# A change to a kernel

A Trainium2 kernel in raw Bass. Each change is traced through the code before it is run; then its result is given, and at the end why.

## The inputs

From the reference program:

~~~python
D_MODEL = 1024
BATCH = 1
SEQ = 256
DEPTH = 2
GRID_W = 64
CTX_LEN = 256
RMS_EPS = 1e-6
N_MOD = 9
FFN_HIDDEN = 2816
GM_GROUPS = 4
GM_WIDTH = 512
GM_CHUNK = 128
DN_HEADS = 4
DN_HEAD_DIM = 128
DN_WIDTH = DN_HEADS * DN_HEAD_DIM
DN_CONV = 5
DN_CHUNK = 64
MLA_HEADS = 8
MLA_NOPE = 64
MLA_ROPE = 32
MLA_QK = MLA_NOPE + MLA_ROPE
MLA_V = 64
MLA_WIDTH = MLA_HEADS * MLA_V
MLA_Q_LORA = 384
MLA_KV_LORA = 256
Q_BLOCK = 128
ROPE_BASE = 10000.0
N_BRANCH = 3
IN_SPLITS = (2 * GM_WIDTH, 3 * DN_WIDTH, DN_WIDTH, 4 * DN_HEADS, MLA_Q_LORA, MLA_KV_LORA + MLA_ROPE, N_BRANCH * D_MODEL)
IN_WIDTH = sum(IN_SPLITS)
kernel_name = 'hybrid_gmlp_deltanet_mla_prefix_dit'
_drawn_inputs = setup_inputs
def setup_inputs(seed: int = 0) -> dict:
    key = jax.random.key(seed)
    keys = iter(jax.random.split(key, 48))
    f32 = jnp.float32
    L, D = DEPTH, D_MODEL
    def nrm(shape, scale):
        return jax.random.normal(next(keys), shape, f32) * scale
    def gain(shape):
        return 1.0 + 0.05 * jax.random.normal(next(keys), shape, f32)
    dt = jnp.exp(jax.random.uniform(next(keys), (L, 2, DN_HEADS), f32, math.log(1e-3), math.log(1e-1)))
    a_log = jnp.log(jax.random.uniform(next(keys), (L, 2, DN_HEADS), f32, 1.0, 16.0))
    return {
        'x': nrm((BATCH, SEQ, D), 1.0),
        'c': nrm((BATCH, D), 1.0),
        'ctx': nrm((BATCH, CTX_LEN, D), 1.0),
        'c_ctx': nrm((D,), 1.0),
        'ada_w': nrm((L, D, N_MOD * D), D ** -0.5),
        'ada_b': nrm((L, N_MOD * D), 0.02),
        'ffn1_norm': gain((L, D)),
        'ffn1_w_gu': nrm((L, D, 2 * FFN_HIDDEN), D ** -0.5),
        'ffn1_w_down': nrm((L, FFN_HIDDEN, D), FFN_HIDDEN ** -0.5),
        'mix_norm': gain((L, D)),
        'w_in': nrm((L, D, IN_WIDTH), D ** -0.5),
        'gm_ln': gain((L, GM_WIDTH)),
        'gm_ws': nrm((L, GM_GROUPS, GM_CHUNK, GM_CHUNK), GM_CHUNK ** -0.5),
        'gm_bs': 1.0 + nrm((L, GM_GROUPS, GM_CHUNK), 0.1),
        'dn_conv': nrm((L, DN_CONV, 3 * DN_WIDTH), DN_CONV ** -0.5),
        'dn_a_log': a_log,
        'dn_dt_bias': jnp.log(jnp.expm1(dt)),
        'dn_out_norm': gain((L, DN_HEAD_DIM)),
        'mla_q_norm': gain((L, MLA_Q_LORA)),
        'mla_w_uq': nrm((L, MLA_Q_LORA, MLA_HEADS * MLA_QK), MLA_Q_LORA ** -0.5),
        'mla_kv_norm': gain((L, MLA_KV_LORA)),
        'mla_w_ukv': nrm((L, MLA_KV_LORA, MLA_HEADS * (MLA_NOPE + MLA_V)), MLA_KV_LORA ** -0.5),
        'mla_qk_norm_q': gain((L, MLA_QK)),
        'mla_qk_norm_k': gain((L, MLA_QK)),
        'w_branch_gm': nrm((L, GM_WIDTH, D), GM_WIDTH ** -0.5),
        'w_branch_dn': nrm((L, DN_WIDTH, D), DN_WIDTH ** -0.5),
        'w_branch_mla': nrm((L, MLA_WIDTH, D), MLA_WIDTH ** -0.5),
        'w_out': nrm((L, D, D), D ** -0.5),
        'ffn2_norm': gain((L, D)),
        'ffn2_w_gu': nrm((L, D, 2 * FFN_HIDDEN), D ** -0.5),
        'ffn2_w_down': nrm((L, FFN_HIDDEN, D), FFN_HIDDEN ** -0.5),
    }
def setup_inputs(seed=0):
    import zlib
    import numpy as np
    out = dict(_drawn_inputs(seed))
    spreads = {}
    factors = {'gm_ln': 3.185,
     'dn_out_norm': 3.54,
     'mla_q_norm': 8.0,
     'mla_kv_norm': 7.604,
     'mla_qk_norm_q': 8.0,
     'mla_qk_norm_k': 8.0}
    for name, (base, spread) in spreads.items():
        noise = np.random.default_rng([zlib.crc32(name.encode()), seed]).standard_normal(out[name].shape)
        drawn = base * np.exp(spread * noise) if base else spread * noise
        out[name] = jnp.asarray(drawn.astype(out[name].dtype))
    for name, factor in factors.items():
        out[name] = (out[name] * factor).astype(out[name].dtype)
    return out
~~~

## The kernel

This version passes the check below. Parts that the changes do not touch are left out, as marked.

~~~python
from contextlib import ExitStack
import numpy as np
import concourse.bass as bass
from concourse import mybir
F32 = mybir.dt.float32
F32R = mybir.dt.float32r
ACT = mybir.ActivationFunctionType
ALU = mybir.AluOpType
AX = mybir.AxisListType
P = 128
D = 1024
DC = D // P
SEQ = 256
CTX = 256
T = SEQ + CTX
DEPTH = 2
# ... lines 17 to 21 left out
HEADS = 4
MH = 8
NOPE = 64
ROPE = 32
QK = NOPE + ROPE
# ... lines 27 to 29 left out
BLOCK = P // 2
LEVELS = 6
UNIT = 256
# ... lines 33 to 59 left out
    def put(name, a, rows=slice(0, P)):
# ... lines 61 to 146 left out
        last = np.zeros((D, UNIT), np.float32)
# ... lines 148 to 181 left out
        def put(name, a, rows=slice(0, P)):
# ... lines 183 to 189 left out
        for what in "qk":
# ... lines 191 to 253 left out
        nt = 4 if l + 1 < DEPTH else 2
# ... lines 255 to 297 left out
def backbone(nc, wts, par_d, cst_d, mod_d, x_d, c_d, out_d):
    number, owner, counts = product_owners()
    split_before = np.cumsum([0] + [k != "raw" for k in KINDS]).tolist()
    with ExitStack() as ctx:
        def sb(name, shape, dt=F32):
            return ctx.enter_context(nc.sbuf_tensor(name, shape, dt))
        def sem(name):
            return ctx.enter_context(nc.semaphore(name))
# ... lines 306 to 312 left out
        rt = sb("rt", [P, 2, T])
# ... lines 314 to 317 left out
        ada_turned = sb("ada_turned", [P, 256])
# ... lines 319 to 331 left out
        ya, yb, yc = at("ya", 36, 4), at("yb", 40, 4), at("yc", 44, 4)
        m_hi = at("m_hi", 0, DC, F32R)
        m_lo = at("m_lo", DC, DC, F32R)
        def view(at, n, w=T):
            return work[:, at * T:at * T + n * w].rearrange("p (n w) -> p n w", w=w)
# ... lines 337 to 351 left out
        cos_q, sin_q, cos_k, sin_k = [ada_turned[:, a:a + 2 * ROPE].rearrange("p (t c) -> p t c", c=ROPE)
                                      for a in (0, 64, 128, 192)]
        kk = view(9, MH)
        qq = view(9 + MH, MH)
        vm = view(25, 4)
        pr = view(29, 4)
        prT = view(33, 2)
        qT = view(0, 4)
        kT = view(4, 4)
        ktok = view(8, 4)
        vtok = view(12, 4)
        S = view(16, 2)
# ... lines 364 to 375 stand in the diff
        convin = work[:, CONV:CONV + 3 * 520].rearrange("p (n s w) -> p n s w", n=3, s=2)
        sig = view(16, 6)
        macc = view(22, 2)
# ... lines 379 to 381 left out
        qk_sq = view(22, 4)
        o_sq = view(0, 4)
        gab = small[:, 0:64].rearrange("p (t c) -> p t c", c=16)
        g = small[:, 64:96].rearrange("p (t c) -> p t c", c=8)
        beta = small[:, 96:128].rearrange("p (t c) -> p t c", c=8)
        t1 = small[:, 128:160].rearrange("p (t c) -> p t c", c=8)
        expa = small[:, 160:168]
        gam, egam, kds, eL = [small[:, a:a + 32].rearrange("p (d t c) -> p d t c", d=2, t=4)
# ... lines 390 to 398 left out
        bank = [ctx.enter_context(nc.psum_tensor(f"bank{i}", [P, 512], F32)) for i in range(8)]
        def C(name, rows=slice(0, P)):
            at, n = CST[name]
            return cst[rows, at:at + n]
# ... lines 403 to 407 left out
        def heads(ap):
            return ap.rearrange("p (h c) -> p h c", h=HEADS)
# ... lines 410 to 470 left out
        def sem2(name):
            return [sem(f"{name}{d}") for d in range(2)]
        gamma_summed = sem("gamma_summed")
        gamma_read = sem("gamma_read")
        gamma_ready = sem("gamma_ready")
        factors_ready = sem("factors_ready")
        corners_zeroed = sem("corners_zeroed")
        decay_made, decay_masked = sem2("decay_made"), sem2("decay_masked")
        decay_exp, gain_exp, gain_ready = sem2("decay_exp"), sem2("gain_exp"), sem2("gain_ready")
# ... lines 480 to 490 stand in the diff
        m_rest_ready = sem("m_rest_ready")
        yb_ready = sem("yb_ready")
        eps_ready = sem("eps_ready")
# ... lines 494 to 498 left out
        class Steps:
# ... lines 500 to 505 left out
            def wait(self, n=None):
                self.eng.wait_ge(self.s, self.n if n is None else n)
        def unit_plan():
            plan, n, m = {}, 0, 0
            def add(key, k):
# ... lines 511 to 514 left out
            for l in range(DEPTH):
# ... lines 516 to 521 left out
                add((l, "norm", 2), 2)
# ... lines 523 to 530 left out
        def halves(nt):
            return [(0, slice(0, SEQ)), (1, slice(SEQ, T))][:nt // SEQ]
        def count_after(q, who):
            return counts[who][q + 1]
        def wait_drained(eng, key):
            q = number[key] if isinstance(key, tuple) else key
            eng.wait_ge(drained[owner[q]], count_after(q, owner[q]))
        def wait_product(eng, key):
            eng.wait_ge(product_made, number[key] + 1)
        def bank_of(key):
# ... lines 541 to 546 stand in the diff
        def outs_before(l, j, d):
            return sum(ORDER[d][b] < width(a) // P for a in range(l + 1) for b in range(4 if a < l else j))
        block = ctx.enter_context(nc.Block())
        def half_source(slot, part):
            at = slot * PANEL + part * HALF
            return ring[:, at:at + HALF]
        class Splits:
            def __init__(self, one):
                self.one, self.n = one, 0
            def next(self, count=1):
                for _ in range(count):
# ... lines 558 to 564 left out
            def upto(self, n):
# ... lines 566 to 568 left out
        def _(sp):
# ... lines 570 to 586 left out
        def _(pool):
# ... lines 588 to 590 left out
            for l in range(DEPTH):
# ... lines 592 to 595 left out
                pool.memset(T_full[:, :, :], 0.0).then_inc(corners_zeroed, 1)
                for j in range(4):
                    it = l * 4 + j
                    for n in range(1, LEVELS):
                        for d in range(2):
                            if n == 1:
                                pool.wait_ge(mt_ready[d], it + 1)
                                for ready in beside_ready:
                                    pool.wait_ge(ready, it)
                            elif n > 2:
                                pool.wait_ge(y_made[d], it * LEVELS + n - 2)
                            mask = C("level")[:, n * BLOCK:(n + 1) * BLOCK].unsqueeze(1).to_broadcast([P, HEADS, BLOCK])
                            pool.tensor_tensor(level[:, d, n % 2, :, :], mt[:, d, :, :], mask,
                                               ALU.mult).then_inc(level_ready[d], 1)
                    for d in range(2):
                        rows = BEFORE[d]
                        factor = beta[rows, ORDER[d][j], 4 * d:4 * d + 4].unsqueeze(2).to_broadcast([BLOCK, HEADS, BLOCK])
                        pool.wait_ge(kk_read[d], it + 1)
                        for ready in level_ready:
# ... lines 615 to 621 stand in the diff
            step = Steps(act, act_step)
            def round_panel(n, sb):
                for part in range(2):
                    b = 2 * sb + part
# ... lines 626 to 629 left out
                    act.activation(w_hi[:, b % HALVES, :], half_source(n % RING, part), ACT.Copy).then_inc(weights_rounded, 1)
            splits = Splits(round_panel)
            def square(key, k, src, rows=slice(0, P), w=T, buf=sq):
                n, m, _ = units[key]
# ... lines 634 to 636 left out
                act.activation(buf[rows, m % 4, 0:w], src, ACT.Square).then_inc(squares, 1)
            def root(key, size, w=T, rows=slice(0, P)):
# ... lines 639 to 642 left out
                act.activation(rt[rows, n % 2, 0:w], bank[4 + n % 2][rows, 0:w], ACT.Sqrt, bias=eps[rows, :],
                               scale=1.0 / size).then_inc(roots, 1)
            def norm(l, i, w, h_key):
                n, m, _ = units[(l, "norm", i)]
# ... lines 647 to 692 left out
            for l in range(DEPTH):
                w = width(l)
                nt = w // P
# ... lines 696 to 720 left out
                def latent_root(n, dst, tiles, size):
                    act.wait_ge(latent_summed, 2 * l + n + 1)
                    act.activation(dst[:, 0:tiles], bank[7][:, 4 * n:4 * n + tiles], ACT.Sqrt, bias=eps[:, :],
                                   scale=1.0 / size).then_inc(latent_rooted, 1)
# ... lines 725 to 791 left out
                for i in range(nt * MH + 2):
                    if i < nt * MH:
# ... lines 794 to 799 left out
                        t, hd = divmod(i, MH)
                        act.activation(pr[:, s, keys], bank[S_BANKS[s]][:, keys], ACT.Exp,
                                       scale=q_root[:, t, hd:hd + 1], bias=nb[:, s:s + 1],
# ... lines 803 to 818 left out
                def conv_in(c):
# ... lines 820 to 827 left out
                    act.activation(acc[:, c % 4, :], bank_of(key)[:, :], ACT.Copy,
                                   scale=par_of("conv", 5 * c + 2, 5 * c + 3))
# ... lines 830 to 838 left out
                def tok_copy(i):
                    act.wait_ge(tokens_turned, 8 * l + i + 1)
                    dst = (vtok if i < 4 else ktok)[:, :, (i % 4) * P:(i % 4 + 1) * P]
                    act.activation(dst, bank[6][:, :].rearrange("p (t c) -> p t c", t=4),
                                   ACT.Copy).then_inc(tokens_kept, 1)
# ... lines 844 to 869 left out
                    tok_copy(i)
                def scaled_heads(dst, src, factor):
                    for hd in range(HEADS):
# ... lines 873 to 922 stand in the diff
                    square((l, "o", i), 0, yb[:, i, 0:w], w=w, buf=o_sq)
                for i in range(4):
                    if i == 2:
# ... lines 926 to 928 left out
                for b, y in ((0, ya), (2, yc)):
                    act.activation(y_hi[b][:, :, 0:w], y[:, :, 0:w], ACT.Copy).then_inc(y_rounded, 1)
                for pair in range(DC // 2):
                    h0 = pair * 9
                    for b in range(3):
# ... lines 934 to 941 left out
                        if pair == 0 and b == 1:
                            act.wait_ge(yb_ready, l + 1)
                            act.activation(y_hi[1][:, :, 0:w], yb[:, :, 0:w], ACT.Copy).then_inc(y_rounded, 1)
                    for b in range(3):
                        splits.past((l, "merge"), h0 + 6 + b)
                    for c in range(2):
                        act.wait_ge(m_added, DC * l + 2 * pair + c + 1)
                        act.activation(m_hi[:, 2 * pair + c, 0:w], macc[:, c, 0:w], ACT.Copy).then_inc(m_rounded, 1)
# ... lines 950 to 954 left out
        def _(pe):
# ... lines 956 to 1111 left out
            for l in range(DEPTH):
# ... lines 1113 to 1201 left out
                for i in range(na + 3):
                    if i < na:
                        a = a0 + i
                        t, hd = divmod(i, MH)
# ... lines 1206 to 1220 left out
                    if i > 2:
                        a = a0 + i - 3
                        t, hd = divmod(i - 3, MH)
# ... lines 1224 to 1227 left out
                        rows = slice(NOPE * (hd % 2), NOPE * (hd % 2) + NOPE)
# ... lines 1229 to 1240 left out
                for c in range(12):
                    std([(l, "qkv", c)], T, u, None, 0)
                    if c == 4:
                        pe.wait_ge(decays_ready, l + 1)
                        by_direction = g.rearrange("p t (d c) -> p d t c", d=2)
                        for d in range(2):
                            pe.matmul(bank[7][:, 16 * d:16 * d + 16].rearrange("p (t c) -> p t c", c=4),
                                      C("upto" if d == 0 else "from"), by_direction[:, d, :, :], start=True, stop=True)
                        for d in range(2):
                            last = pe.matmul(bank[7][:, 32 + 16 * d:48 + 16 * d].rearrange("p (t c) -> p t c", c=4),
# ... lines 1251 to 1259 left out
                        sums((l, "qk", 5 + i), buf=qk_sq)
                for i in range(4):
                    pe.wait_ge(root_used, units[(l, "qk", 4 + i)][0] + 1)
                    turn(4 + i, kT[:, i, :])
# ... lines 1264 to 1319 stand in the diff
                        pe.wait_ge(xt_ready[d], (it + 1) * DEPTHS)
                        a, b = BEFORE[d], BEHIND[d]
                        for hd in range(HEADS):
# ... lines 1323 to 1354 stand in the diff
                    sums((l, "o", c), w, o_sq)
                for gq in range(4):
                    for b in range(3):
# ... lines 1358 to 1383 left out
        def _(dve):
            step = Steps(dve, dve_step)
            tt, ts, stt = dve.tensor_tensor, dve.tensor_scalar, dve.scalar_tensor_tensor
# ... lines 1387 to 1401 left out
            def square_sum(key, k, w):
                n, m, _ = units[key]
                total, fresh = sq[:, m % 4, 0:w], sq[:, (m + 2) % 4, 0:w]
# ... lines 1405 to 1438 left out
            def modulations(l, n):
# ... lines 1440 to 1448 left out
                i, what = divmod(n, 3)
# ... lines 1450 to 1519 left out
            for l in range(DEPTH):
# ... lines 1521 to 1634 left out
                for i in range(nt * MH + 3):
# ... lines 1636 to 1653 left out
                    if i > 2:
                        a = a0 + i - 3
                        t, hd = divmod(i - 3, MH)
                        rows = slice(NOPE * (hd % 2), NOPE * (hd % 2) + NOPE)
# ... lines 1658 to 1667 left out
                def qk_norm(i):
                    r = reciprocal_root((l, "qk", i))
                    if i < 4:
                        stt(qT[:, i, :], qT[:, i, :], float(P) ** -0.5, r, ALU.mult, ALU.mult).then_inc(root_used, 1)
                    else:
                        tt(kT[:, i - 4, :], kT[:, i - 4, :], r, ALU.mult).then_inc(root_used, 1)
                dve.wait_ge(borders_zeroed, l + 1)
                for c in range(12):
# ... lines 1676 to 1679 left out
                    for tap in (0, 1, 3, 4):
# ... lines 1681 to 1683 left out
                        if tap < 4:
                            step(last)
                            step.wait()
                        else:
                            last.then_inc(conv_done, 1)
                    if c == 6:
                        dve.wait_ge(gamma_summed, l + 1)
                        sums_of = bank[7][:, 0:64].rearrange("p (n d t c) -> p n d t c", n=2, d=2, t=4)
                        step(dve.tensor_copy(gam, sums_of[:, 0, :, :, :]))
                        dve.tensor_copy(eL, sums_of[:, 1, :, :, :]).then_inc(gamma_read, 1)
                        step.wait()
                        dve.wait_ge(gamma_read, l + 1)
                        tt(kds, eL, gam, ALU.subtract).then_inc(gamma_ready, 1)
                    if c >= 6:
                        qk_norm(c - 6)
                    if c == 10:
                        splits.upto(START[l, "z"] + 2)
                qk_norm(6)
                qk_norm(7)
                splits.upto(START[l, "z"] + 3)
                dve.wait_ge(root_used, units[(l, "qk", 7)][0] + 1)
                dve.wait_ge(tokens_kept, 8 * (l + 1))
# ... lines 1706 to 1722 stand in the diff
                        dve.wait_ge(kk_made[d], it + 1)
# ... lines 1724 to 1732 stand in the diff
                        step.wait()
                        step(tt(XT[:, d, :, :], C("ident_block").unsqueeze(1).to_broadcast([P, HEADS, BLOCK]),
# ... lines 1735 to 1743 stand in the diff
                            x = X[:, d, :, :]
                            tt(x, x, ONE[d][:, 0:HEADS * BLOCK].rearrange("p (h c) -> p h c", h=HEADS),
                               ALU.subtract).then_inc(x_ready[d], 1)
                            if n < LEVELS - 1:
                                dve.wait_ge(x_ready[d], it * LEVELS + n + 1)
                                dve.transpose(XT[:, d, :, :], x).then_inc(xt_ready[d], 1)
                            else:
                                if j == 0:
                                    dve.wait_ge(corners_zeroed, l + 1)
                                moved = ONE[d][:, HEADS * BLOCK:].rearrange("p (h c) -> p h c", h=HEADS)
                                for rows in (LOW, HIGH):
# ... lines 1755 to 1789 stand in the diff
                    if i == 2:
                        splits.past((l, "merge"), 0)
                    r = reciprocal_root((l, "o", i), w)
                    stt(yb[:, i, 0:w], yb[:, i, 0:w], par_of("dn_out"), r, ALU.mult, ALU.mult).then_inc(root_used, 1)
# ... lines 1794 to 1796 left out
                tt(yb[:, :, 0:w], yb[:, :, 0:w], sq[:, :, 0:w], ALU.mult).then_inc(yb_ready, 1)
                def y_rest(b, y, n):
                    dve.wait_ge(y_rounded, 3 * l + n)
                    tt(y_lo[b][:, :, 0:w], y[:, :, 0:w], y_hi[b][:, :, 0:w].bitcast(F32),
                       ALU.subtract).then_inc(y_rest_ready, 1)
# ... lines 1802 to 1805 left out
                y_rest(1, yb, 3)
                dve.wait_ge(yb_ready, l + 1)
                for pair in range(DC // 2):
                    h0 = pair * 9
                    splits.past((l, "merge"), h0 + 5)
                    for b in range(3):
                        splits.past((l, "merge"), h0 + 6 + b)
                        for c in range(2):
# ... lines 1814 to 1818 left out
                            tt(dst, sig[:, 2 * b + c, 0:w], bank_of(key)[:, 0:w], ALU.mult).then_inc(drained["v"], 1)
                            if b:
                                wait_drained(dve, key)
                                last = tt(m, m, mtmp[:, c, 0:w], ALU.add)
                                if b == 1:
                                    step(last)
                                    step.wait()
# ... lines 1826 to 1861 left out
~~~

## The check

Each version is built for the chip and then run in the instruction-level simulator with its race detector on. The run must end, and the outputs must be finite and agree with the reference within bounds. A version can fail by a data race, a semaphore race, a deadlock, NaN or inf, wrong values, a read of memory that it has not written, or a refusal by the build. The simulator fills memory that was never written with NaN and refuses most reads of bytes that still belong to an earlier tile. The race detector takes semaphore waits and drains, with what follows from them, as order. Queue order serves between TensorE's matmuls and transposes, except in the row-tile case below; on another engine it does not order a compute instruction's write after an earlier compute instruction's read, whatever the distance. It also counts as data races, when nothing orders them, two engines on one PSUM bank and 32-partition quadrant, reads included; two matmuls from different row tiles of one tiling mode into one bank and quadrant; and two Pool instructions in which different Q7 cores both read or both write the same 16 partitions, the cores being counted from each operand's start partition. A wait on an engine's compute instruction covers its earlier compute instructions. Most reads of SBUF or PSUM bytes last written under another tensor's name are refused, padding included.

## Change 1, to the kernel above

~~~diff
--- before.py
+++ after.py
@@ -364,12 +364,14 @@
         E = view(18, 2)
         EG = view(20, 2)
         att = view(22, 2)
-        kg = view(24, 2)
-        blocks = view(26, 5).rearrange("p n (d h c) -> p n d h c", d=2, h=HEADS)
-        mt, beside, X, XT, Y = [blocks[:, n, :, :, :] for n in range(5)]
+        kd = view(24, 2)
+        blocks = view(26, 4).rearrange("p n (d h c) -> p n d h c", d=2, h=HEADS)
+        mt, X, XT, Y = [blocks[:, n, :, :, :] for n in range(4)]
+        V = view(30, 2)
         level = view(32, 2).rearrange("p d (n h c) -> p d n h c", n=2, h=HEADS)
         T_full = view(34, 2)
-        vnew, kd, nwT = E, kg, view(32, 2)
+        beside = ada_turned[:, :].rearrange("p (h c) -> p h c", h=HEADS)
+        gain_q = rt
         vT = view(32, 2)
         acc = view(26, 4)
         CONV = 16 * T
@@ -480,11 +482,11 @@
         kk_made, kk_read = sem2("kk_made"), sem2("kk_read")
         kq_made, kq_read = sem2("kq_made"), sem2("kq_read")
         mt_ready, level_ready, beside_ready = sem2("mt_ready"), sem2("level_ready"), sem2("beside_ready")
+        keyed_made, keyed_ready = sem2("keyed_made"), sem2("keyed_ready")
         y_made, y_kept = sem2("y_made"), sem2("y_kept")
         xy_made, x_ready, xt_ready = sem2("xy_made"), sem2("x_ready"), sem2("xt_ready")
         corner_made, t_ready = sem2("corner_made"), sem2("t_ready")
-        kg_ready, kd_ready = sem2("kg_ready"), sem2("kd_ready")
-        w_made, w_kept = sem2("w_made"), sem2("w_kept")
+        kd_ready = sem2("kd_ready")
         fresh_made, fresh_ready = sem2("fresh_made"), sem2("fresh_ready")
         out_made, out_kept = sem2("out_made"), sem2("out_kept")
         state_made, state_ready = sem2("state_made"), sem2("state_ready")
@@ -541,6 +543,7 @@
             return bank[number[key] % 4]
         ORDER = [[2, 3, 0, 1], [3, 2, 1, 0]]
         ONE, TWO = [bank[4], bank[6]], [bank[5], bank[7]]
+        FRESH, STATE = [bank[0], bank[2]], [bank[1], bank[3]]
         LOW, HIGH = slice(0, BLOCK), slice(BLOCK, P)
         BEFORE, BEHIND = [LOW, HIGH], [HIGH, LOW]
         DEPTHS = LEVELS - 1
@@ -615,7 +618,7 @@
                             pool.wait_ge(ready, (it + 1) * DEPTHS)
                         if d:
                             pool.wait_ge(beside_ready[0], it + 1)
-                        pool.tensor_tensor(beside[rows, d, :, :], beside[rows, d, :, :], factor,
+                        pool.tensor_tensor(beside[rows, :, :], beside[rows, :, :], factor,
                                            ALU.mult).then_inc(beside_ready[d], 1)
         @block.scalar
         def _(act):
@@ -873,50 +876,62 @@
                         c = slice(hd * P, (hd + 1) * P)
                         last = act.activation(dst[:, c], src[:, c], ACT.Copy, scale=factor[:, hd:hd + 1])
                     return last
+                def keep_output(d, j):
+                    t = ORDER[d][j]
+                    if j >= 0 and j % 2 == 0 and t < nt:
+                        act.wait_ge(out_made[d], outs_before(l, j, d) + 1)
+                        act.activation(yb[:, :, t * P:(t + 1) * P], heads(FRESH[d][:, :]), ACT.Copy).then_inc(out_kept[d], 1)
+                def decay_keys(d, j):
+                    if j < 3:
+                        act.wait_ge(state_made[d], 3 * l + j)
+                        t = ORDER[d][j]
+                        scaled_heads(kd[:, d, :], ktok[:, t, :], kds[:, d, t, :]).then_inc(kd_ready[d], 1)
+                def blocks_of(ap):
+                    return ap[:, 0:HEADS * BLOCK].rearrange("p (h c) -> p h c", h=HEADS)
+                def decays(j):
+                    for d in range(2):
+                        act.wait_ge(decay_masked[d], l * 4 + j + 1)
+                        act.activation(E[:, d, :], E[:, d, :], ACT.Exp).then_inc(decay_exp[d], 1)
+                        act.wait_ge(gain_ready[d], l * 4 + j)
+                        act.activation(EG[:, d, :], FRESH[d][:, :], ACT.Exp).then_inc(gain_exp[d], 1)
+                def fresh_values(d, j):
+                    act.wait_ge(fresh_made[d], l * 4 + j + 1)
+                    scaled_heads(V[:, d, :], FRESH[d], beta[:, ORDER[d][j], 4 * d:4 * d + 4]).then_inc(fresh_ready[d], 1)
+                decays(0)
+                act.wait_ge(gamma_ready, l + 1)
+                act.activation(eL, eL, ACT.Exp)
+                act.activation(kds, kds, ACT.Exp)
+                step(act.activation(egam, gam, ACT.Exp))
+                step.wait()
+                act.activation(egam, egam, ACT.Copy, scale=-1.0).then_inc(factors_ready, 1)
+                act.wait_ge(factors_ready, l + 1)
                 for j in range(4):
                     it = l * 4 + j
-                    tiles = [ORDER[d][j] for d in range(2)]
-                    for d in range(2):
-                        act.wait_ge(decay_masked[d], it + 1)
-                        act.activation(E[:, d, :], E[:, d, :], ACT.Exp).then_inc(decay_exp[d], 1)
-                        act.activation(EG[:, d, :], ONE[d][:, :], ACT.Exp).then_inc(gain_exp[d], 1)
-                    if j == 0:
-                        act.wait_ge(gamma_ready, l + 1)
-                        act.activation(eL, eL, ACT.Exp)
-                        act.activation(kds, kds, ACT.Exp)
-                        act.activation(egam, gam, ACT.Exp).then_inc(factors_ready, 1)
-                        act.wait_ge(factors_ready, l + 1)
-                    for d in range(2):
-                        scaled_heads(kg[:, d, :], ktok[:, tiles[d], :], egam[:, d, tiles[d], :]).then_inc(kg_ready[d], 1)
+                    if j:
+                        for d in range(2):
+                            fresh_values(d, j - 1)
                     for n in range(1, LEVELS):
                         for d in range(2):
                             act.wait_ge(y_made[d], it * LEVELS + n)
-                            act.activation(Y[:, d, :, :], TWO[d][:, 0:HEADS * BLOCK].rearrange("p (h c) -> p h c", h=HEADS),
-                                           ACT.Copy).then_inc(y_kept[d], 1)
+                            act.activation(Y[:, d, :, :], blocks_of(TWO[d]), ACT.Copy).then_inc(y_kept[d], 1)
+                        if n == 1:
+                            for d in range(2):
+                                keep_output(d, j - 1)
+                        if n > 2 and n < 5:
+                            decay_keys(n - 3, j)
                     for d in range(2):
                         rows = BEHIND[d]
                         act.wait_ge(y_made[d], (it + 1) * LEVELS)
-                        act.activation(Y[rows, d, :, :], TWO[d][rows, 0:HEADS * BLOCK].rearrange("p (h c) -> p h c", h=HEADS),
-                                       ACT.Copy).then_inc(y_kept[d], 1)
+                        act.activation(Y[rows, d, :, :], blocks_of(TWO[d])[rows, :, :], ACT.Copy).then_inc(y_kept[d], 1)
                     for d in range(2):
                         rows, cols = BEFORE[d], BEHIND[d]
                         act.wait_ge(corner_made[d], it + 1)
-                        act.activation(heads(T_full[rows, d, :])[:, :, cols],
-                                       ONE[d][rows, 0:HEADS * BLOCK].rearrange("p (h c) -> p h c", h=HEADS),
+                        act.activation(heads(T_full[rows, d, :])[:, :, cols], blocks_of(ONE[d])[rows, :, :],
                                        ACT.Copy, scale=-1.0).then_inc(t_ready[d], 1)
-                    for d in range(2):
-                        act.wait_ge(w_made[d], it + 1)
-                        act.activation(nwT[:, d, :], TWO[d][:, :], ACT.Copy, scale=-1.0).then_inc(w_kept[d], 1)
                     if j < 3:
-                        for d in range(2):
-                            scaled_heads(kd[:, d, :], ktok[:, tiles[d], :], kds[:, d, tiles[d], :]).then_inc(kd_ready[d], 1)
-                    if j % 2 == 0:
-                        for d in range(2):
-                            t = tiles[d]
-                            if t < nt:
-                                act.wait_ge(out_made[d], outs_before(l, j, d) + 1)
-                                act.activation(yb[:, :, t * P:(t + 1) * P], heads(TWO[d][:, :]),
-                                               ACT.Copy).then_inc(out_kept[d], 1)
+                        decays(j + 1)
+                for d in range(2):
+                    fresh_values(d, 3)
                 for d in range(2):
                     act.wait_ge(out_kept[d], outs_before(l, 4, d))
                 for i in range(4):
@@ -1264,56 +1279,114 @@
                 pe.wait_ge(root_used, units[(l, "qk", 7)][0] + 1)
                 pe.wait_ge(tokens_kept, 8 * (l + 1))
                 pe.wait_ge(gamma_read, l + 1)
+                def each(what, d, j):
+                    t = ORDER[d][j]
+                    for hd in range(HEADS):
+                        last = what(hd, slice(hd * P, (hd + 1) * P), slice(t * P, (t + 1) * P))
+                    return last
+                def mm(out, lhsT, rhs, start=True, stop=True):
+                    return pe.matmul(out, lhsT, rhs, start=start, stop=stop)
+                def by_block(out, lhsT, rhs):
+                    for hd in range(HEADS):
+                        for rows in (LOW, HIGH):
+                            last = mm(out[rows, hd * BLOCK:(hd + 1) * BLOCK], lhsT[rows, hd, :], rhs[rows, hd, :])
+                    return last
+                def decay(d, j):
+                    t = ORDER[d][j]
+                    if j:
+                        pe.wait_ge(kq_read[d], l * 4 + j)
+                    elif d == 0:
+                        wait_drained(pe, (l, "z", 3))
+                    upto = C("upto" if d == 0 else "from")
+                    each(lambda hd, c, _: mm(FRESH[d][:, c], g[:, t, 4 * d + hd:4 * d + hd + 1].to_broadcast([P, P]),
+                                             upto), d, j).then_inc(decay_made[d], 1)
+                def fresh(d, j):
+                    pe.wait_ge(t_ready[d], l * 4 + j + 1)
+                    pe.wait_ge(kq_read[d], l * 4 + j + 1)
+                    if j < 3:
+                        pe.wait_ge(decay_masked[d], l * 4 + j + 2)
+                        pe.wait_ge(gain_exp[d], l * 4 + j + 2)
+                    if j:
+                        pe.wait_ge(keyed_ready[d], 3 * l + j)
+                    t = ORDER[d][j]
+                    each(lambda hd, c, _: mm(FRESH[d][:, c], T_full[:, d, c], V[:, d, c] if j else vtok[:, t, c]),
+                         d, j).then_inc(fresh_made[d], 1)
+                def state(d, j):
+                    pe.wait_ge(fresh_ready[d], l * 4 + j + 1)
+                    pe.wait_ge(kd_ready[d], 3 * l + j + 1)
+                    each(lambda hd, c, _: mm(STATE[d][:, c], kd[:, d, c], V[:, d, c]), d, j).then_inc(state_made[d], 1)
+                def outs(d, j):
+                    if ORDER[d][j] < nt:
+                        pe.wait_ge(fresh_ready[d], l * 4 + j + 1)
+                        pe.wait_ge(gain_ready[d], l * 4 + j + 1)
+                        def head_out(hd, c, _):
+                            if j:
+                                mm(FRESH[d][:, c], S[:, d, c], gain_q[:, d, c], stop=False)
+                            return mm(FRESH[d][:, c], V[:, d, c], att[:, d, c], start=j == 0)
+                        each(head_out, d, j).then_inc(out_made[d], 1)
+                def keyed(d, j):
+                    pe.wait_ge(state_ready[d], 3 * l + j)
+                    each(lambda hd, c, t: mm(STATE[d][:, c], kT[:, hd, t], S[:, d, c]), d, j).then_inc(keyed_made[d], 1)
+                def key_query(d, j):
+                    if j:
+                        pe.wait_ge(fresh_ready[d], l * 4 + j)
+                        pe.wait_ge(out_kept[d], outs_before(l, j, d))
+                    else:
+                        pe.wait_ge(decay_masked[d], l * 4 + 1)
+                        pe.wait_ge(gain_exp[d], l * 4 + 1)
+                    each(lambda hd, c, t: mm(FRESH[d][:, c], kT[:, hd, t], qT[:, hd, t]), d, j).then_inc(kq_made[d], 1)
+                for d in range(2):
+                    decay(d, 0)
                 for j in range(4):
                     it = l * 4 + j
-                    tiles = [ORDER[d][j] for d in range(2)]
-                    def each(what, d):
-                        for hd in range(HEADS):
-                            last = what(hd, slice(hd * P, (hd + 1) * P), slice(tiles[d] * P, (tiles[d] + 1) * P))
-                        return last
-                    def mm(out, lhsT, rhs, start=True, stop=True):
-                        return pe.matmul(out, lhsT, rhs, start=start, stop=stop)
-                    def by_block(out, lhsT, rhs):
-                        for hd in range(HEADS):
-                            for rows in (LOW, HIGH):
-                                last = mm(out[rows, hd * BLOCK:(hd + 1) * BLOCK], lhsT[rows, hd, :], rhs[rows, hd, :])
-                        return last
+                    def first_half(n, d):
+                        pe.wait_ge(level_ready[d], it * DEPTHS + n)
+                        pe.wait_ge(x_ready[d], it * LEVELS + n)
+                        if n == 1:
+                            pe.wait_ge(kk_read[d], it + 1)
+                        by_block(TWO[d], level[:, d, n % 2, :, :], X[:, d, :, :]).then_inc(y_made[d], 1)
+                    def second_half(n, d):
+                        pe.wait_ge(y_kept[d], it * LEVELS + n)
+                        if n > 1:
+                            pe.wait_ge(xt_ready[d], it * DEPTHS + n - 1)
+                        elif it:
+                            pe.wait_ge(t_ready[d], it)
+                        last = by_block(ONE[d], XT[:, d, :, :], Y[:, d, :, :])
+                        if n == LEVELS - 1:
+                            last = by_block(ONE[d][:, HEADS * BLOCK:], Y[:, d, :, :], XT[:, d, :, :])
+                        last.then_inc(xy_made[d], 1)
+                    def beside_level(n, d):
+                        if n == 1 and j:
+                            outs(d, j - 1)
+                        elif n == 2:
+                            key_query(d, j)
+                        elif n == 3 and j:
+                            keyed(d, j)
                     for d in range(2):
-                        if j:
-                            pe.wait_ge(state_ready[d], 3 * l + j)
-                        upto = C("upto" if d == 0 else "from")
-                        each(lambda hd, c, t: mm(ONE[d][:, c], g[:, tiles[d], 4 * d + hd:4 * d + hd + 1].to_broadcast([P, P]),
-                                                 upto), d).then_inc(decay_made[d], 1)
-                    for d in range(2):
-                        pe.wait_ge(out_kept[d], outs_before(l, j, d))
-                        each(lambda hd, c, t: mm(TWO[d][:, c], kT[:, hd, t], kT[:, hd, t]), d).then_inc(kk_made[d], 1)
-                    for d in range(2):
-                        pe.wait_ge(decay_masked[d], it + 1)
-                        pe.wait_ge(gain_exp[d], it + 1)
-                        each(lambda hd, c, t: mm(ONE[d][:, c], kT[:, hd, t], qT[:, hd, t]), d).then_inc(kq_made[d], 1)
+                        if it:
+                            pe.wait_ge(y_kept[d], it * LEVELS)
+                        each(lambda hd, c, t: mm(TWO[d][:, c], kT[:, hd, t], kT[:, hd, t]), d, j).then_inc(kk_made[d], 1)
+                    if j:
+                        for d in range(2):
+                            fresh(d, j - 1)
                     for n in range(1, LEVELS):
                         for d in range(2):
-                            pe.wait_ge(level_ready[d], it * DEPTHS + n)
-                            pe.wait_ge(x_ready[d], it * LEVELS + n)
-                            if n == 1:
-                                pe.wait_ge(kk_read[d], it + 1)
-                            by_block(TWO[d], level[:, d, n % 2, :, :], X[:, d, :, :]).then_inc(y_made[d], 1)
+                            if n == 1 and j:
+                                state(d, j - 1)
+                            first_half(n, d)
+                        beside_level(n, 0)
                         for d in range(2):
-                            pe.wait_ge(y_kept[d], it * LEVELS + n)
-                            if n == 1:
-                                pe.wait_ge(kq_read[d], it + 1)
-                            else:
-                                pe.wait_ge(xt_ready[d], it * DEPTHS + n - 1)
-                            last = by_block(ONE[d], XT[:, d, :, :], Y[:, d, :, :])
-                            if n == LEVELS - 1:
-                                last = by_block(ONE[d][:, HEADS * BLOCK:], Y[:, d, :, :], XT[:, d, :, :])
-                            last.then_inc(xy_made[d], 1)
+                            second_half(n, d)
+                        beside_level(n, 1)
+                    if j < 3:
+                        for d in range(2):
+                            decay(d, j + 1)
                     for d in range(2):
                         pe.wait_ge(beside_ready[d], it + 1)
                         pe.wait_ge(x_ready[d], (it + 1) * LEVELS)
                         a, b = BEFORE[d], BEHIND[d]
                         for hd in range(HEADS):
-                            last = mm(TWO[d][b, hd * BLOCK:(hd + 1) * BLOCK], beside[a, d, hd, :], X[a, d, hd, :])
+                            last = mm(TWO[d][b, hd * BLOCK:(hd + 1) * BLOCK], beside[a, hd, :], X[a, d, hd, :])
                         last.then_inc(y_made[d], 1)
                     for d in range(2):
                         pe.wait_ge(y_kept[d], (it + 1) * LEVELS)
@@ -1323,32 +1396,10 @@
                             last = mm(ONE[d][a, hd * BLOCK:(hd + 1) * BLOCK], Y[b, d, hd, :],
                                       heads(T_full[b, d, :])[:, hd, b])
                         last.then_inc(corner_made[d], 1)
-                    for d in range(2):
-                        pe.wait_ge(kg_ready[d], it + 1)
-                        pe.wait_ge(t_ready[d], it + 1)
-                        each(lambda hd, c, t: mm(TWO[d][:, c], kg[:, d, c], T_full[:, d, c]), d).then_inc(w_made[d], 1)
-                    for d in range(2):
-                        if j:
-                            pe.wait_ge(w_kept[d], it + 1)
-                        def fresh(hd, c, t):
-                            last = mm(ONE[d][:, c], T_full[:, d, c], vtok[:, tiles[d], c], stop=j == 0)
-                            if j:
-                                last = mm(ONE[d][:, c], nwT[:, d, c], S[:, d, c], start=False)
-                            return last
-                        each(fresh, d).then_inc(fresh_made[d], 1)
-                    for d in range(2):
-                        pe.wait_ge(fresh_ready[d], it + 1)
-                        if tiles[d] < nt:
-                            pe.wait_ge(w_kept[d], it + 1)
-                            pe.wait_ge(gain_ready[d], it + 1)
-                            def outs(hd, c, t):
-                                if j:
-                                    mm(TWO[d][:, c], S[:, d, c], EG[:, d, c], stop=False)
-                                return mm(TWO[d][:, c], vnew[:, d, c], att[:, d, c], start=j == 0)
-                            each(outs, d).then_inc(out_made[d], 1)
-                        if j < 3:
-                            pe.wait_ge(kd_ready[d], 3 * l + j + 1)
-                            each(lambda hd, c, t: mm(ONE[d][:, c], kd[:, d, c], vnew[:, d, c]), d).then_inc(state_made[d], 1)
+                for d in range(2):
+                    fresh(d, 3)
+                for d in range(2):
+                    outs(d, 3)
                 for d in range(2):
                     pe.wait_ge(out_kept[d], outs_before(l, 4, d))
                 for c in range(2):
@@ -1706,17 +1757,52 @@
                 def per_head(x, n=P):
                     return x.unsqueeze(2).to_broadcast([x.shape[0], HEADS, n])
                 dve.wait_ge(gamma_read, l + 1)
+                def betas(d, j):
+                    return beta[:, ORDER[d][j], 4 * d:4 * d + 4]
+                def new_state(d, j):
+                    dve.wait_ge(state_made[d], 3 * l + j + 1)
+                    dve.wait_ge(out_made[d], outs_before(l, j + 1, d))
+                    if j == 0:
+                        dve.tensor_copy(S[:, d, :], STATE[d][:, :]).then_inc(state_ready[d], 1)
+                    else:
+                        for hd in range(HEADS):
+                            c = slice(hd * P, (hd + 1) * P)
+                            last = stt(S[:, d, c], S[:, d, c], eL[:, d, ORDER[d][j], hd:hd + 1], STATE[d][:, c],
+                                       ALU.mult, ALU.add)
+                        last.then_inc(state_ready[d], 1)
+                def keyed_values(d, j):
+                    dve.wait_ge(keyed_made[d], 3 * l + j)
+                    t = ORDER[d][j]
+                    for hd in range(HEADS):
+                        c = slice(hd * P, (hd + 1) * P)
+                        last = stt(V[:, d, c], STATE[d][:, c], egam[:, d, t, hd:hd + 1], vtok[:, t, c], ALU.mult, ALU.add)
+                    last.then_inc(keyed_ready[d], 1)
+                def add_output(d, j):
+                    t = ORDER[d][j]
+                    if j % 2 and t < nt:
+                        out = yb[:, :, t * P:(t + 1) * P]
+                        dve.wait_ge(out_made[d], outs_before(l, j, d) + 1)
+                        dve.wait_ge(out_kept[1 - d], outs_before(l, j, 1 - d))
+                        tt(out, out, heads(FRESH[d][:, :]), ALU.add).then_inc(out_kept[d], 1)
+                def gained_queries(d, j):
+                    t = ORDER[d][j]
+                    dve.wait_ge(gain_exp[d], l * 4 + j + 1)
+                    dve.wait_ge(out_made[d], outs_before(l, j, d))
+                    tt(heads(gain_q[:, d, :]), heads(EG[:, d, :]), qT[:, :, t * P:(t + 1) * P], ALU.mult).then_inc(gain_ready[d], 1)
+                def scores(d, j):
+                    dve.wait_ge(kq_made[d], l * 4 + j + 1)
+                    tt(att[:, d, :], FRESH[d][:, :], E[:, d, :], ALU.mult).then_inc(kq_read[d], 1)
+                def decays(j):
+                    for d in range(2):
+                        dve.wait_ge(decay_made[d], l * 4 + j + 1)
+                        for hd in range(HEADS):
+                            c = slice(hd * P, (hd + 1) * P)
+                            last = stt(E[:, d, c], FRESH[d][:, c], gam[:, d, ORDER[d][j], hd:hd + 1],
+                                       C("not_upto" if d == 0 else "not_from"), ALU.subtract, ALU.min)
+                        last.then_inc(decay_masked[d], 1)
+                decays(0)
                 for j in range(4):
                     it = l * 4 + j
-                    tiles = [ORDER[d][j] for d in range(2)]
-                    betas = [beta[:, tiles[d], 4 * d:4 * d + 4] for d in range(2)]
-                    for d in range(2):
-                        dve.wait_ge(decay_made[d], it + 1)
-                        for hd in range(HEADS):
-                            c = slice(hd * P, (hd + 1) * P)
-                            last = stt(E[:, d, c], ONE[d][:, c], gam[:, d, tiles[d], hd:hd + 1],
-                                       C("not_upto" if d == 0 else "not_from"), ALU.subtract, ALU.min)
-                        last.then_inc(decay_masked[d], 1)
                     for d in range(2):
                         a, b = BEFORE[d], BEHIND[d]
                         gram, e = heads(TWO[d][:, :]), heads(E[:, d, :])
@@ -1724,9 +1810,9 @@
                         dve.wait_ge(decay_exp[d], it + 1)
                         for rows in (LOW, HIGH):
                             step(tt(mt[rows, d, :, :], gram[rows, :, rows], e[rows, :, rows], ALU.mult))
-                        tt(beside[a, d, :, :], gram[a, :, b], e[a, :, b], ALU.mult).then_inc(kk_read[d], 1)
+                        tt(beside[a, :, :], gram[a, :, b], e[a, :, b], ALU.mult).then_inc(kk_read[d], 1)
                         step.wait()
-                        tt(mt[:, d, :, :], mt[:, d, :, :], per_head(betas[d], BLOCK), ALU.mult).then_inc(mt_ready[d], 1)
+                        tt(mt[:, d, :, :], mt[:, d, :, :], per_head(betas(d, j), BLOCK), ALU.mult).then_inc(mt_ready[d], 1)
                         dve.wait_ge(mt_ready[d], it + 1)
                         step(tt(XT[:, d, :, :], mt[:, d, :, :],
                                 C("level")[:, 0:BLOCK].unsqueeze(1).to_broadcast([P, HEADS, BLOCK]), ALU.mult))
@@ -1735,9 +1821,8 @@
                                 XT[:, d, :, :], ALU.subtract))
                         step.wait()
                         dve.transpose(X[:, d, :, :], XT[:, d, :, :]).then_inc(x_ready[d], 1)
-                    for d in range(2):
-                        dve.wait_ge(kq_made[d], it + 1)
-                        tt(att[:, d, :], ONE[d][:, :], E[:, d, :], ALU.mult).then_inc(kq_read[d], 1)
+                    if j == 0:
+                        dve.wait_ge(factors_ready, l + 1)
                     for n in range(1, LEVELS):
                         for d in range(2):
                             dve.wait_ge(xy_made[d], it * DEPTHS + n)
@@ -1755,35 +1840,25 @@
                                     last = tt(heads(T_full[rows, d, :])[:, :, rows], XT[rows, d, :, :], moved[rows, :, :],
                                               ALU.subtract)
                                 last.then_inc(xt_ready[d], 1)
-                        if n < 3:
-                            d = n - 1
-                            dve.wait_ge(gain_exp[d], it + 1)
-                            tt(heads(EG[:, d, :]), heads(EG[:, d, :]), qT[:, :, tiles[d] * P:(tiles[d] + 1) * P],
-                               ALU.mult).then_inc(gain_ready[d], 1)
-                    for d in range(2):
-                        dve.wait_ge(fresh_made[d], it + 1)
-                        tt(heads(vnew[:, d, :]), heads(ONE[d][:, :]), per_head(betas[d]), ALU.mult).then_inc(fresh_ready[d], 1)
-                    if j == 0:
-                        dve.wait_ge(factors_ready, l + 1)
-                    for d in range(2):
-                        if j < 3:
-                            dve.wait_ge(state_made[d], 3 * l + j + 1)
-                            if j == 0:
-                                dve.tensor_copy(S[:, d, :], ONE[d][:, :]).then_inc(state_ready[d], 1)
-                            else:
-                                for hd in range(HEADS):
-                                    c = slice(hd * P, (hd + 1) * P)
-                                    last = stt(S[:, d, c], S[:, d, c], eL[:, d, tiles[d], hd:hd + 1], ONE[d][:, c],
-                                               ALU.mult, ALU.add)
-                                last.then_inc(state_ready[d], 1)
-                    if j % 2:
-                        for d in range(2):
-                            t = tiles[d]
-                            if t < nt:
-                                out = yb[:, :, t * P:(t + 1) * P]
-                                dve.wait_ge(out_made[d], outs_before(l, j, d) + 1)
-                                dve.wait_ge(out_kept[1 - d], outs_before(l, j, 1 - d))
-                                tt(out, out, heads(TWO[d][:, :]), ALU.add).then_inc(out_kept[d], 1)
+                        if n == 1 and j:
+                            for d in range(2):
+                                add_output(d, j - 1)
+                            new_state(0, j - 1)
+                        elif n == 2:
+                            if j:
+                                new_state(1, j - 1)
+                            for d in range(2):
+                                gained_queries(d, j)
+                        elif n == 3:
+                            for d in range(2):
+                                scores(d, j)
+                        elif n == 4 and j:
+                            for d in range(2):
+                                keyed_values(d, j)
+                    if j < 3:
+                        decays(j + 1)
+                for d in range(2):
+                    add_output(d, 3)
                 for d in range(2):
                     dve.wait_ge(out_kept[d], outs_before(l, 4, d))
                 for i in range(4):
~~~

### Trace

1. The hunks, in order.
- Views: `kg` becomes `kd` (columns 24-25 T of `work`). `blocks` shrinks to four: mt 26, X 27, XT 28, Y 29. `V` is new at 30-31. `beside` moves to `ada_turned`, `gain_q` is `rt`, and vnew and nwT go.
- Semaphores: `keyed_made` and `keyed_ready` are added; the kg and w pairs go.
- PSUM: `FRESH` = banks 0, 2 and `STATE` = banks 1, 3. ONE/TWO stay on 4 to 7.
- Pool: `beside[rows, :, :]` without d.
- ACT: factors first, negated `egam`, deferred `fresh_values`, `keep_output`, `decay_keys`, `decays(j+1)`.
- PE: the tail of tile j-1 moves into the trip of tile j, `fresh` before the levels, `state` and `outs` in level 1; `decay(d, j+1)` comes after the levels; new `keyed`.
- DVE: the same pipelining, with `keyed_values`, `gained_queries`, `scores`.

2. Sizes. A block is 2·4·64 = 512 = one T, so four fill 26-29. V takes 30-31, level 32-33, T_full 34-35, and `ya` starts at 36. `beside` is 4·64 = 256, all of `ada_turned`. `rt` is [P, 2, 512], as EG is. No view overlaps another live one.

3. Do both directions collide in the single `beside`? d=0 uses `BEFORE[0]` = LOW and d=1 HIGH, in the DVE write, the Pool scale and the PE operand `beside[a, hd, :]`. Rewriting at j+1 follows `kk_made` of j+1, queued behind PE's read. Closed. The same tensor holds the cos/sin tables, read in attention before this point. Whether these are rebuilt each layer stands in left-out lines; the storage is already shared with the ada work. This stays unread.

4. Arithmetic. Before: T·v − (T·kg)·S, then beta. Now `keyed` gives kT.T @ S = K·S, `V = STATE*egam + vtok` with egam negated, and `fresh` gives T_full.T @ V, then beta. By associativity these are equal. The negation follows `step.wait()`; `factors_ready` covers eL and kds as earlier ACT instructions, and DVE waits for it before the level loop, hence before `new_state` and `keyed_values`.

5. FRESH[0], l=0. `decay(0,0)` waits for z 3 drained. The z drains are left out; `sq` holding the gate suggests one owner. Then DVE reads (`decay_masked` 1) and ACT reads only after that wait, so the two reads of bank 0 do not meet. `key_query(0,0)` waits for decay_masked 1 and gain_exp 1; `scores` gives kq_read 1. `decay(0,1)` waits for kq_read 1. `fresh(0,0)`, in trip 1, waits for t_ready 1, kq_read 1, decay_masked 2, gain_exp 2. ACT scales it (fresh_ready 1), `outs(0,0)` waits for that, `keep_output` drains it, and `key_query(0,1)` waits for fresh_ready 1 and out_kept `outs_before(0,1,0)` = 1. Every overwrite has its reader waited for.

6. Middle and last trips. At j=3, `fresh(d,2)` needs kq_read 3, decay_masked 4, gain_exp 4, keyed_ready 2. The tail `fresh(d,3)` needs kq_read 4 and keyed_ready 3; `keyed_values` ran at j=1,2,3, three increments. In layer 1 nt=2, so outs at j=0,1 are skipped; `key_query` then rests on fresh_ready, the last reader of FRESH. Closed.

7. STATE. `state(d, j-1)` overwrites what `keyed_values(d, j-1)` read; PE passed keyed_ready in `fresh(d, j-1)` just before. `keyed(d,j)` waits for state_ready 3l+j. Three states per layer are made, matching `3 * l + j + 1` with j up to 2. Only DVE reads these banks, and the last read precedes `fresh(d,3)`, hence the merge products.

8. SBUF reuse.
- V: DVE writes it at n=4 after keyed_made, which is queued behind state and outs of j-1. ACT writes it after fresh_made, past PE's read.
- S: `new_state` waits for state_made and for out_made up to that tile; `keyed` is earlier in the PE queue.
- kd: `decay_keys(d,j)` waits for state_made 3l+j, the previous reader.
- EG: ACT waits for gain_ready l·4+j before rewriting.
- gain_q: DVE waits for out_made `outs_before(l,j,d)`.
- att: kq_made follows outs(j-1) in the PE queue.
- E: DVE's rewrite waits for decay_made, which waited for kq_read; its own earlier reads are thus covered.
- `rt` for the o roots: ACT reaches these after out_kept of both directions, which follows outs(3).

9. ONE/TWO and row tiles. The kk matmul waits for `y_kept[d]` ≥ it·6; five levels plus one make 6 per trip. `second_half` at n=1 no longer waits for kq_read but for `t_ready[d]` ≥ it, so ONE's corner, written from the other row tile, is complete and read by ACT. At the first trip, banks 4 to 7 were released by root_used, tokens_kept and gamma_read. T_full is read by `fresh(j-1)` before the xy_made that admits the new diagonals at n=5. Closed.

10. Does the pipeline lock? Trip 1:
- PE issues kk; `fresh(·,0)` needs the ACT and DVE `decays(1)` from the end of trip 0. They need decay_made, which PE issued before its corner work, and gain_ready 1, given at n=2.
- ACT `fresh_values` comes before its y copies and needs only fresh_made. PE `state(0,0)` needs fresh_ready 1 and kd_ready 1, made at n=3 of trip 0 (d=1 at n=4).
- PE `outs(1,0)` follows `second_half(1,1)`; ACT `keep_output` follows its n=1 copies, so out_made arrives.
- DVE at n=1 waits for state_made[0], already issued, and out_made[0]. At n=2 it does direction 1.
- `key_query(0,1)` sits between halves of n=2 and needs out_kept, which ACT gives before its n=2 copies. `keyed(0,1)` at n=3 needs state_ready[0] from DVE n=1; `keyed(1,1)` needs it from n=2.
- DVE `scores` at n=3 need kq_made[1], issued after `second_half(2,1)`; `keyed_values` at n=4 need keyed_made[1], issued after `second_half(3,1)`.
No cycle. In trip 2 `add_output(1,1)` waits for out_kept[0] ≥ 1, given in trip 1.

11. Is `out_kept[d]` raised unordered by ACT and DVE? ACT raises it for even tiles, DVE for odd. DVE waits for out_made of tile 1, and PE passed `key_query(d,1)`, with its out_kept wait, before making it. The same holds for tile 3 and across layers. Ordered.

12. Operands. The Trainium skill's VectorE PSUM rule allows one PSUM tensor input: each new `stt` and `tt` has at most one, with SBUF for the rest. Pool's `beside` operands are in SBUF. `ORDER[d][j]` at j = -1 is a legal Python index, guarded by `j >= 0`. In `outs`, j=0 uses start=True on the V product, otherwise the S product starts; each head's group closes before the next start in that bank.

13. Weighing: no printed line gives a fault. The riskiest new access is the shared use of FRESH by decay, fresh, outs and key-query; `fresh`'s waits for `decay_masked` and `gain_exp` and `key_query`'s for `out_kept` close it. What remains is unseen: whether `ada_turned` must survive a layer, and who drains z. The forecast is a pass.

Verdict before the run: it passes the check (chance of passing: 82 in 100).

### Result

The version passed the check. It also gave the right result on a Trainium2 chip.

## Why change 1 passed

A near version deadlocked:

~~~text
DeadlockException: Deadlock detected!
simulate(): machine quiescent with 39 timeline(s) still parked — deadlock:
  core 0 I-2005: parked on SemWait { wait: SyncWait { sync_type: semaphore, id: 199, ant_name: Some("y_made0"), wait_mode: sem_ge_imm, wait_value: Some(15), wait_reg: None }, receive_overhead_ns: 8 }
  core 0 I-20937: parked on SemWait { wait: SyncWait { sync_type: semaphore, id: 203, ant_name: Some("xy_made0"), wait_mode: sem_ge_imm, wait_value: Some(12), wait_reg: None }, receive_overhead_ns: 7 }
[cut]
~~~

From that version to this one:

~~~diff
--- before.py
+++ after.py
@@ -1842,10 +1842,10 @@
                                 last.then_inc(xt_ready[d], 1)
                         if n == 1 and j:
+                            for d in range(2):
+                                add_output(d, j - 1)
                             new_state(0, j - 1)
                         elif n == 2:
                             if j:
                                 new_state(1, j - 1)
-                                for d in range(2):
-                                    add_output(d, j - 1)
                             for d in range(2):
                                 gained_queries(d, j)
~~~

The pipelining was most likely to break where FRESH must be drained before it is refilled. PE issues `key_query(0, 2)` inside level 2 of the third tile, ahead of `second_half(2, 0)`. It waits for `out_kept[0]` to reach `outs_before(0, 2, 0)` = 2, and the second increment is DVE's `add_output(0, 1)`. The passing version calls it at `n == 1 and j`. There DVE has waited only for the level-1 products. Both `outs(0, 1)` and `outs(1, 1)` can be issued without a level-2 result.

The near version calls `add_output` under `n == 2`, after DVE's wait for level 2: `it * DEPTHS + n` = 10 + 2 = 12. That is exactly the printed wait of `xy_made0` for 12. PE cannot issue that product while `key_query(0, 2)` waits for the drain, and the drain is behind DVE's wait. The printed wait of `y_made0` for 2·6 + 3 = 15 is for the first half of level 3. Both ACT, past level 2, and Pool, at n = 5, wait for that count, and the message does not name the engine. The PE wait is in the cut part of the message; `out_kept0` at 2 is the likely one.

The cycle rests on queue order: PE, DVE and ACT each take these instructions and waits in the order in which the code issues them. Trip 1 does not meet the cycle, because there `key_query(0, 1)` needs ACT's `keep_output(0, 0)`.

The trace in hindsight. The forecast was right. Step 10 decided it, but its deadlock walk is thin at the place that matters. It traces `key_query(0,1)`, whose `out_kept` comes from ACT, and for trip 2 covers only `add_output(1,1)` waiting for `out_kept[0]` ≥ 1. It never asks when DVE gives `out_kept[0]` = 2 to `key_query(0,2)`, the wait that the near version could not meet. "No cycle" is true here, yet was not shown for that trip. Steps 3 and 5 rested partly on left-out lines about `ada_turned` and the z drains. The pass settles both for the check, and the chip run gave the right result.

To carry over. When a tile's tail is interleaved with the next tile's levels across in-order queues, trace a trip for each engine that drains the shared bank. The drain must stand before the draining engine's first wait on a product that is issued behind the bank's refill.
